# A change to a kernel

A Trainium2 kernel in raw Bass. Each change is traced through the code before it is run; then its result is given, and at the end why.

## The inputs

From the reference program:

~~~python
D_MODEL = 2048
BATCH = 1
SEQ = 256
DEPTH = 1
CHUNK = 64
N_META = 16
HEAD_DIM = 128
SB_HEADS = 8
FOX_HEADS = 8
SB_WIDTH = SB_HEADS * HEAD_DIM
FOX_WIDTH = FOX_HEADS * HEAD_DIM
MIX_WIDTH = SB_WIDTH + FOX_WIDTH
C_IN = 3 * SB_WIDTH + 4 * FOX_WIDTH + FOX_HEADS
Q_BLOCK = 128
PEER_HEADS = 8
PEER_TOPK = 16
N_KEYS = 128
N_EXPERTS = N_KEYS * N_KEYS
D_KEY = 256
PEER_BLOCK = 128
EPS = 1e-6
N_ATTN_HEADS = 8
ATTN_WIDTH = N_ATTN_HEADS * HEAD_DIM
MOBA_BLOCK = 256
MOBA_TOPK = 3
Q_CHUNK = 32
ROPE_THETA = 10000.0
SSM_WIDTH = D_MODEL // 2
SSM_GROUP = 16
SSM_GROUPS = SSM_WIDTH // SSM_GROUP
SSM_STATE = 64
FFN_HIDDEN = 5632
CONV_WIDTH = 3
N_BRANCHES = 2
N_MOD = 6
IN_WIDTH = 3 * ATTN_WIDTH + SSM_WIDTH + N_BRANCHES * D_MODEL
NEG_INF = -1e30
_drawn_inputs = setup_inputs
def setup_inputs(seed=0):
    out = dict(first_inputs(seed))
    for name, value in second_inputs(seed + 1).items():
        if name != "x":
            out[name + "_2"] = value
    return out
def setup_inputs(seed=0):
    import zlib
    import numpy as np
    out = dict(_drawn_inputs(seed))
    spreads = {}
    factors = {'fox_q_gain': 4.75,
     'fox_k_gain': 5.353,
     'sb_out_gain': 2.991,
     'fox_out_gain': 4.491,
     'norm_ffn': 2.714,
     'b_mod_2': 7.94,
     'norm1_g_2': 8.0,
     'q_norm_g_2': 8.0,
     'k_norm_g_2': 8.0,
     'ssm_lambda_re_2': 64.0,
     'ssm_lambda_im_2': 64.0,
     'ssm_log_dt_2': 64.0,
     'ssm_b_re_2': 64.0,
     'ssm_b_im_2': 64.0,
     'ssm_c_re_2': 64.0,
     'ssm_c_im_2': 64.0,
     'w_glu_2': 3.336,
     'b_glu_2': 196.793,
     'norm2_g_2': 8.0,
     'conv_b_2': 33.473}
    for name, (base, spread) in spreads.items():
        noise = np.random.default_rng([zlib.crc32(name.encode()), seed]).standard_normal(out[name].shape)
        drawn = base * np.exp(spread * noise) if base else spread * noise
        out[name] = __import__('jax').numpy.asarray(drawn.astype(out[name].dtype))
    for name, factor in factors.items():
        out[name] = (out[name] * factor).astype(out[name].dtype)
    return out
~~~

## The kernel

This version passes the check below. Parts that the changes do not touch are left out, as marked.

~~~python
from contextlib import ExitStack, contextmanager
import numpy as np
import concourse.bass as bass
from concourse import mybir
F32 = mybir.dt.float32
F32R = mybir.dt.float32r
BF16 = mybir.dt.bfloat16
I32 = mybir.dt.int32
U32 = mybir.dt.uint32
ALU = mybir.AluOpType
ACT = mybir.ActivationFunctionType
AX = mybir.AxisListType
P = 128
SEQ = 256
META = 16
KEYS = META + SEQ
D = 2048
KC = D // P
HEADS = 8
# ... lines 20 to 27 left out
N_SUB = 128
# ... lines 29 to 33 left out
MOD_RING = 4
# ... lines 35 to 46 left out
STREAM = [("w_in", 112), ("w_out", 32), ("w_query", 32), ("peer_u", 256), ("peer_v", 256), ("w_in_2", 128),
          ("w_glu", 8), ("w_attn_br", 16), ("w_ssm_br", 16), ("w_out_2", 32), ("w_up", 176), ("w_down", 88)]
FIRST = {}
_n = 0
for _name, _halves in STREAM:
    FIRST[_name] = _n
# ... lines 53 to 55 left out
class Steps:
    def __init__(self, eng, sem):
        self.eng, self.sem, self.done, self.turn = eng, sem, 0, 0
    def link(self, ins):
        ins.then_inc(self.sem, 1)
        self.done += 1
        self.eng.wait_ge(self.sem, self.turn + self.done)
    @contextmanager
    def loop(self, turns, links, first=0):
# ... lines 65 to 73 left out
def build(nc, d, out):
    ctx = ExitStack()
    with ctx:
        def sb(name, shape, dt=F32):
            return ctx.enter_context(nc.sbuf_tensor(name, shape, dt))
# ... lines 79 to 87 left out
        at_big = -(-nc.sbuf_base // 32) * 32
        big = sb("big", [P, 128 * SEQ])
        ident = sb("ident", [P, P])
# ... lines 91 to 95 left out
        swap = sb("swap", [P, P])
        ramp = sb("ramp", [P, SEQ])
        onecol = sb("onecol", [P, 63])
        at_causal = -(-nc.sbuf_base // 32) * 32
        causal = sb("causal", [P, 2, KEYS])
        vecs = sb("vecs", [P, 240])
# ... lines 102 to 110 stand in the diff
        posi = late[:, 352:608].bitcast(I32)
        lamp = late[:, 608:768].rearrange("p (a b) -> p a b", a=5)
        at_small_t = -(-nc.sbuf_base // 32) * 32
# ... lines 114 to 119 stand in the diff
            for s in shape:
                n *= s
            assert start + n <= 128 * SEQ
            v = big[:, start:start + n]
            if len(shape) == 1:
# ... lines 125 to 143 left out
        fox_P, fox_PT, fox_vn = region(13056, 416), region(13472, 640), region(14112, 384)
        fox_sum, sb_sum = region(14496, SEQ), region(14752, SEQ)
# ... lines 146 to 151 stand in the diff
        modring_mid, modmid = region(16 * KEYS, 2, D), region(12544, D)
        ask_hi = nc.alloc_sbuf_tensor_at("ask_hi", [P, KC, SEQ], F32R, offset=at_big + 4 * 8448)
        ask_lo = nc.alloc_sbuf_tensor_at("ask_lo", [P, KC, SEQ], F32R, offset=at_big + 4 * 14592)
        fox_hi = nc.alloc_sbuf_tensor_at("fox_hi", [P, 8, SEQ], F32R, offset=at_big + 4 * 24320)
        fox_lo = nc.alloc_sbuf_tensor_at("fox_lo", [P, 8, SEQ], F32R, offset=at_big + 4 * 26368)
        hm = region(0, KC, SEQ)
        up_base = small_t[:, 0:2, :].rearrange("p a b -> p (a b)")
        ga = region(0, N_SUB, SEQ)
# ... lines 160 to 170 left out
        rows_bf = nc.alloc_sbuf_tensor_at("rows_bf", [P, 4, P], BF16, offset=at_rstd)
        rows_one = rows_bf[:, :, :]
        cols_three = [nc.alloc_sbuf_tensor_at(f"cols_three_{t}", [P, 3, P], BF16, offset=offset)
                      for t, offset in enumerate((at_causal, at_causal + 768, at_rstd + 4 * KEYS, at_late + 2048))]
        weight_parts = nc.alloc_sbuf_tensor_at("weight_parts", [P, 3, SEQ], BF16, offset=at_scrap)
# ... lines 176 to 181 stand in the diff
        lam_sin, lam_sinh = rstd[:, 1, 0:32], rstd[:, 1, 32:64]
        modring_late = region(0, MOD_RING, D)
# ... lines 184 to 217 left out
        x1_saved, x1_back, x0_again = sem("x1_saved"), sem("x1_back"), sem("x0_again")
# ... lines 219 to 241 left out
        decay_ready, decay_turned, decay_kept = (sem("decay_" + n) for n in "ready turned kept".split())
        head_sum = sem("head_sum")
        head_var = sem("head_var")
        head_rstd = sem("head_rstd")
        head_wide = sem("head_wide")
        qk_ready = sem("qk_ready")
        sb_z, sb_soft, sb_vt, sb_v, sb_log, sb_after, sb_logw, sb_expw, sb_out, sb_free, sb_squared, sb_added, sb_summed = (
            sem("sb_" + n) for n in "z soft vt v log after logw expw out free squared added summed".split())
# ... lines 250 to 252 left out
        ma_staged, ma_scores, ma_v, ma_max, ma_exp, ma_p, ma_pt, ma_ptc, ma_out = (
            sem("ma_" + n) for n in "staged scores v max exp p pt ptc out".split())
# ... lines 255 to 259 left out
        row_ready, best_ready, best_exp, picks_done, picks_turned, picks_ready = (
            sem("pk_" + n) for n in "row best exp done turned ready".split())
        cols_hot, rows_hot, gates_done, gates_used, gelu_used = (
            sem("g_" + n) for n in "cols rows done used gelu".split())
# ... lines 264 to 266 left out
        ang_ready, sin_ready, rot_sq, swapped, rot_done = (sem("r_" + n) for n in "ang sin sq swapped done".split())
# ... lines 268 to 300 left out
        def _(pool):
# ... lines 302 to 373 left out
            pool.wait_ge(stage_lo, N_SUB)
# ... lines 375 to 381 left out
        def _(pe):
# ... lines 383 to 386 left out
            def dense(name, chunk0, width, turns=None, inputs=None):
                first, n = turns or (0, dict(STREAM)[name] // 8)
# ... lines 389 to 398 left out
            def head_sums(of, width, bank):
                for i in range(4):
                    for q in range(4):
                        o = width - of[4 * i + q].shape[-1]
                        last = pe.matmul(PS[32 * q:32 * q + 32, bank, o:width], onecol[:, 31 - i:63 - i], of[4 * i + q],
# ... lines 404 to 415 stand in the diff
                if True:
                    for c in range(4):
                        pe.wait_ge(banks_free, g * 4 + (chunk0 + c + 1))
                        for half in range(2):
                            for kc in range(8):
# ... lines 421 to 427 left out
                                hi, lo = (hhi[:, half * 8:, o:], hlo[:, half * 8:, o:]) if halves is None else halves[half]
# ... lines 429 to 463 left out
            def spread(name, turns, first, staged):
                h0_ = FIRST[name]
                def body(g, opening):
                    for b in range(4):
                        pe.wait_ge(stage_lo, g * 4 + (staged + b + 1))
                        for half in range(2):
                            if opening and b == 0 and half == 1:
                                pe.wait_ge(banks_free, 4 + 336 + 2 * FC)
                            for m in range(8):
                                if m % 4 == 0:
                                    pe.wait_ge(lo_ready, g * 16 + 2 * (RING + h0_ + 2 * b + half) + m // 4 + 1)
                                mm = half * 8 + m
                                at_ = slice(m * P, (m + 1) * P)
                                last = three(PS[:, (mm // 2 + 4) % 8, (mm % 2) * SEQ:(mm % 2 + 1) * SEQ], whi[:, half, at_],
                                             wlo[:, half, at_], hhi[:, b % 2, META:], hlo[:, b % 2, META:],
                                             opening and b == 0 and mm % 2 == 0, False, skip_group_check=True)
                                if m % 4 == 3:
                                    last.then_inc(quarters_used, 1)
                if first:
# ... lines 483 to 491 stand in the diff
                        for half in range(2):
                            for q in range(2):
                                pe.wait_ge(lo_ready, g * 16 + 2 * (RING + h0_ + 2 * b + half) + q + 1)
                                for t in range(2):
                                    o_ = slice(META + t * P, META + (t + 1) * P)
                                    bank = PS[:, t * 4 + half * 2 + q, :]
                                    pe.matmul(bank, hhi[:, b % 2, o_], whi[:, half, quarter(q)], start=opens, stop=False, skip_group_check=True)
                                    pe.matmul(bank, hhi[:, b % 2, o_], wlo[:, half, quarter(q)], start=False, stop=False, skip_group_check=True)
# ... lines 500 to 508 stand in the diff
                                     start=True, stop=True)
# ... lines 510 to 517 left out
            pe.matmul(PS[:, 6, 0:KEYS], ones[:, :], rstd[:, 1, :], start=True, stop=True).then_inc(sums, 1)
            def fox_scores(h):
                pe.wait_ge(qk_ready, 2 * h + 2)
                pe.wait_ge(fa_ptc, 2 * h)
                for t in range(2):
# ... lines 523 to 529 stand in the diff
                for k in range(2):
                    pe.transpose(PS[:, 3, k * P:(k + 1) * P], fox_v[:, h, META + k * P:META + (k + 1) * P], ident[:, :])
                pe.transpose(PS[0:META, 3, 2 * P:3 * P], fox_v[:, h, 0:META], ident[:, :]).then_inc(fa_vt, 1)
# ... lines 533 to 547 left out
            def fox_square_sum():
                pe.wait_ge(fa_added, HEADS - 2)
                pe.matmul(PS[:, 4, SEQ:2 * SEQ], ones[:, :], fox_sum, start=True, stop=False)
                pe.wait_ge(fa_squared, HEADS)
# ... lines 552 to 580 left out
            def sb_square_sum():
                pe.wait_ge(sb_added, HEADS - 2)
                pe.matmul(PS[:, 7, SEQ:2 * SEQ], ones[:, :], sb_sum, start=True, stop=False)
                pe.wait_ge(sb_squared, HEADS)
                pe.matmul(PS[:, 7, SEQ:2 * SEQ], ones[:, :], sb_sq, start=False, stop=True).then_inc(sb_summed, 1)
            def beside_in(c):
# ... lines 587 to 591 left out
                if c == 7:
                    pe.wait_ge(decay_ready, 1)
                    for t in range(2):
                        last = pe.transpose(PS[:, 5, t * HEADS:(t + 1) * HEADS], sumf[:, META + t * P:META + (t + 1) * P],
                                            ident[0:HEADS, 0:HEADS])
                    last.then_inc(decay_turned, 1)
                if c == 16:
                    pe.wait_ge(banks_free, 4 + 16)
                    head_sums([sq16[:, 8 + n, :] if n < 8 else sq16[:, n - 8, META:] for n in range(16)], KEYS, 7)
# ... lines 601 to 608 stand in the diff
                        fox_values(h)
                    if c == f:
# ... lines 611 to 632 left out
            for n in range(KC):
                pe.wait_ge(banks_free, 56 + n + 1)
                for half in range(2):
                    hi, lo = (fox_hi, fox_lo) if half == 0 else (hhi[:, 0:8, META:], hlo[:, 0:8, META:])
# ... lines 637 to 668 left out
            for n in range(6):
                pe.transpose(PS[:, 4 + n // 4, (n % 4) * P:(n % 4 + 1) * P], sel[:, n % 3, n // 3, :],
                             ident[:, :]).then_inc(picks_turned, 1)
# ... lines 672 to 686 left out
            for k in range(4):
                pe.wait_ge(rows_hot, BESIDE + min(k + 1, 2))
                pe.wait_ge(cols_hot, BESIDE + k + 1)
# ... lines 690 to 697 stand in the diff
                    for t in range(2):
# ... lines 699 to 704 stand in the diff
            last.then_inc(sums, 1)
            pe.wait_ge(modw_used, N_MOD * KC + MOD_RING)
# ... lines 707 to 717 left out
            def read_out(n):
# ... lines 719 to 721 left out
                for k, (part, of) in enumerate(((0, ta), (2, tb), (1, q_), (1, p))):
                    for q in range(4):
                        last = pe.matmul(PS[32 * q:32 * q + 32, 6, 0:SEQ], cc[:, part, 4 * n + q, :], of[:, q, :],
                                         start=k == 0, stop=k == 3)
# ... lines 726 to 738 stand in the diff
                pe.wait_ge(qk_ready, 16 + r + 1)
# ... lines 740 to 833 left out
        def _(sc):
# ... lines 835 to 843 left out
            def copy_out(name, chunk0, tiles, at, dst, func, width):
                with sc.Fori(0, tiles // 4) as g:
                    for k in range(4):
                        split(g, FIRST[name] + 2 * at, 2 * k + 2)
                        sc.wait_ge(quarters_used, g * 16 + 2 * (PAIRS + FIRST[name] + 2 * (at + k + 1)))
                        f(dst(g * 4 + (at + k)), PS[:, k, 0:width], func).then_inc(banks_free, 1)
            def copy_squares(name, dst, squares_to, width, turns=(0, 4)):
                with sc.Fori(*turns) as g:
                    for k in range(4):
                        split(g, FIRST[name], 2 * k + 2)
# ... lines 854 to 861 stand in the diff
                    for k in range(4):
                        split(g, FIRST[name], 2 * k + 2)
            def split_input(n, src, base, group, o, shift=None):
                for k in range(src.shape[1] // group):
                    sc.wait_ge(in_f32, n + k + 1)
                    if shift is not None:
# ... lines 868 to 873 left out
            def spread_in(name, turns, of, staged, last, lead=0, of_lead=None, beside=None):
                def body(g, end, of, to=None):
                    for k in range(4):
                        if not (end and k == 3):
                            sc.wait_ge(quarters_used, g * 16 + 2 * (PAIRS + FIRST[name] + 2 * k))
                            f(hhi[:, (k + 1) % 2, META:], to if to is not None and k == 3 else of(g * 4 + (k + 1)),
                              ACT.Copy).then_inc(stage_hi, 1)
                        if not (end and last and k == 3):
                            split(g, FIRST[name], 2 * k + 2)
                if lead:
                    f(hhi[:, 0, META:], of_lead(0), ACT.Copy).then_inc(stage_hi, 1)
                    with sc.Fori(0, lead - 1) as g:
                        body(g, False, of_lead)
                    body(lead - 1, False, of_lead, of(4 * lead))
                    sc.wait_ge(stage_lo, 4 * lead)
                    sc.dma_start(x2[:, :, :], d["x1"]).then_inc(x1_back, 16)
                if beside is not None:
                    for g in range(lead, 9):
                        body(g, False, of)
                        beside(g)
                    lead = 9
                with sc.Fori(lead, turns - 1) as g:
                    body(g, False, of)
                body(turns - 1, True, of)
            def root(n):
                sc.wait_ge(var_ready, n)
                f(rstd[:, 0, :], rstd[:, 0, :], ACT.Sqrt).then_inc(rstd_ready, 1)
# ... lines 901 to 911 left out
            def split_quarter(m, q):
                if q == 0:
                    sc.wait_ge(raw_in[m % RING], 16 * (m // RING + 1))
                sc.wait_ge(quarters_used, 2 * m + q + 1)
                f(whi[:, m % PAIRS, quarter(q)], raw[:, m % RING, quarter(q)], ACT.Copy).then_inc(hi_ready, 1)
            def split_half(m):
                for q in range(2):
                    split_quarter(m, q)
            def beside_in(c):
                if c == 5:
                    sc.wait_ge(flog_in, 1)
                    s.link(f(logt, logf, ACT.Abs))
# ... lines 924 to 930 stand in the diff
                for h in range(HEADS):
# ... lines 932 to 968 left out
                if c == 49:
                    sc.wait_ge(mvar, 1)
                    f(rstd[:, 0, 0:SEQ], rstd[:, 0, 0:SEQ], ACT.Sqrt).then_inc(mrstd, 1)
                if c == 53:
# ... lines 973 to 975 left out
                    f(rstd[:, 1, 0:SEQ], rstd[:, 1, 0:SEQ], ACT.Sqrt).then_inc(mrstd, 1)
# ... lines 977 to 1029 left out
            def gelus(g, start, k):
                split(g, FIRST["peer_u"] + 2 * start, 2 * k + 2)
                sc.wait_ge(quarters_used, g * 16 + 2 * (PAIRS + FIRST["peer_u"] + 2 * (start + k + 1)))
                f(ga[:, g * 4 + (start + k), :], PS[:, k, 0:SEQ], ACT.Gelu).then_inc(banks_free, 1)
# ... lines 1034 to 1054 left out
            for c in range(GATED, N_SUB):
# ... lines 1056 to 1068 left out
                f(ga[:, c, 4 * b:], PS[:, c % 4, 4 * b:SEQ], ACT.Gelu).then_inc(banks_free, 1)
            sc.wait_ge(quarters_used, 2 * (PAIRS + FIRST["peer_v"]))
# ... lines 1071 to 1077 left out
            def state_steps(g):
# ... lines 1079 to 1086 left out
                elif g == 7:
                    sc.wait_ge(lam_b, 1)
# ... lines 1089 to 1102 stand in the diff
                if n >= 2 and at == 0:
                    sc.wait_ge(s5_x, n - 1)
# ... lines 1105 to 1157 left out
            for c in range(64):
                beside_in_2(c)
                for at in range(4):
# ... lines 1161 to 1167 stand in the diff
                if c == 48:
                    sc.wait_ge(s5_y, 8)
# ... lines 1170 to 1206 left out
            f(early[:, 0, :, SEQ:SEQ + 2], mod[:, 48:64].unsqueeze(2).to_broadcast([P, KC, 2]), ACT.Copy).then_inc(early_hi, 1)
# ... lines 1208 to 1266 left out
        def _(dv):
# ... lines 1268 to 1273 left out
            def split(g, first, n):
                for k in range(2):
                    m = first + n + k
                    for q in range(2):
                        dv.wait_ge(hi_ready, g * 16 + (2 * m + q + 1))
                        dv.tensor_tensor(wlo[:, m % PAIRS, quarter(q)], raw[:, m % RING, quarter(q)],
                                         whi[:, m % PAIRS, quarter(q)], ALU.subtract).then_inc(lo_ready, 1)
# ... lines 1281 to 1284 left out
            def split_input(n, src, base, group, o):
                for k in range(src.shape[1] // group):
                    dv.wait_ge(in_hi, n + k + 1)
                    where = slice(base + k * group, base + (k + 1) * group)
                    dv.tensor_tensor(hlo[:, where, o:], src[:, k * group:(k + 1) * group, :], hhi[:, where, o:],
                                     ALU.subtract).then_inc(in_ready, 1)
            def spread_in(name, turns, of, staged, last, lead=0, of_lead=None, beside=None):
                def body(g, end, of, to=None, beside=None):
                    for k in range(4):
                        if not (end and k == 3):
                            dv.wait_ge(stage_hi, g * 4 + (staged + k + 2))
                            dv.tensor_tensor(hlo[:, (k + 1) % 2, META:],
                                             to if to is not None and k == 3 else of(g * 4 + (k + 1)), hhi[:, (k + 1) % 2, META:],
                                             ALU.subtract).then_inc(stage_lo, 1)
                        if not (end and last and k == 3):
                            split(g, FIRST[name], 2 * k + 2)
                        if beside is not None:
                            beside(g, k)
                if lead:
                    dv.wait_ge(stage_hi, staged + 1)
                    dv.tensor_tensor(hlo[:, 0, META:], of_lead(0), hhi[:, 0, META:], ALU.subtract).then_inc(stage_lo, 1)
                    with dv.Fori(0, lead - 1) as g:
                        body(g, False, of_lead)
                    body(lead - 1, False, of_lead, of(4 * lead))
                if beside is not None:
                    for g in range(lead, turns - 1):
                        body(g, False, of, None, beside)
                else:
                    with dv.Fori(lead, turns - 1) as g:
                        body(g, False, of)
                body(turns - 1, True, of)
            def normalise(turn, width, x, h, group0, gain, shift=None, bank=7):
                o = KEYS - width
                dv.wait_ge(sums, turn)
                link(dv.tensor_scalar(rstd[:, 1, 0:width], PS[:, bank, 0:width], 1.0 / D, EPS, ALU.mult, ALU.add))
                dv.reciprocal(rstd[:, 0, 0:width], rstd[:, 1, 0:width]).then_inc(var_ready, 1)
                def first_split(k):
                    m, q = k // 2, k % 2
                    dv.wait_ge(hi_ready, 2 * m + q + 1)
                    dv.tensor_tensor(wlo[:, m, quarter(q)], raw[:, m, quarter(q)], whi[:, m, quarter(q)],
                                     ALU.subtract).then_inc(lo_ready, 1)
                if turn == 1:
                    first_split(0)
                dv.wait_ge(rstd_ready, turn)
                def low(k):
                    dv.wait_ge(in_hi, group0 + k + 1)
                    if shift is None:
                        dv.tensor_tensor(hlo[:, 4 * k:4 * k + 4, o:], h[:, 4 * k:4 * k + 4, :], hhi[:, 4 * k:4 * k + 4, o:],
                                         ALU.subtract).then_inc(in_ready, 1)
# ... lines 1334 to 1337 left out
                for k in range(4):
# ... lines 1339 to 1341 left out
                    if turn == 1 and k < 3:
                        first_split(k + 1)
                    if k > 0:
                        low(k - 1)
                low(3)
            def head_variance(turn, width, bank=4):
# ... lines 1348 to 1353 stand in the diff
            def reduce_angle(ang, num):
# ... lines 1355 to 1361 left out
            link(dv.memset(rstd[:, :, :], 1.0))
# ... lines 1363 to 1366 left out
            for n, one in enumerate((s5_gel, ma_free, ma_free, rot_done, act_ready)):
# ... lines 1368 to 1373 stand in the diff
            vec = lambda c: vecs[:, c:c + 1]
            dv.wait_ge(sums_by_four, 1)
            dv.tensor_scalar(rstd[:, 1, :], PS[:, 7, 0:KEYS], 1.0 / 32, None, ALU.mult).then_inc(sums_kept, 1)
            normalise(1, KEYS, x0, h0, 0, lambda c: vec(V_MIX + c), None, 6)
            dv.wait_ge(c_ready, 1)
            def accumulate(part, kc, acc, row):
# ... lines 1380 to 1386 left out
            def split_quarter(m, q):
                dv.wait_ge(hi_ready, 2 * m + q + 1)
                dv.tensor_tensor(wlo[:, m % PAIRS, quarter(q)], raw[:, m % RING, quarter(q)],
                                 whi[:, m % PAIRS, quarter(q)], ALU.subtract).then_inc(lo_ready, 1)
# ... lines 1391 to 1393 left out
            def one_variance(part, of):
                link(dv.tensor_scalar(rstd[:, part, 0:SEQ], of, 1.0 / 1024, EPS, ALU.mult, ALU.add))
                dv.reciprocal(rstd[:, part, 0:SEQ], rstd[:, part, 0:SEQ]).then_inc(mvar, 1)
            def fox_mask(h):
                first, second = fox_P[:, 0:META + P], fox_P[:, META + P:]
# ... lines 1399 to 1405 left out
            def fox_weigh(h):
                first, second = fox_P[:, 0:META + P], fox_P[:, META + P:]
# ... lines 1408 to 1423 left out
            def beside_in(c):
# ... lines 1425 to 1427 left out
                if c == 4:
                    dv.wait_ge(flog, 1)
                    dv.tensor_scalar(logf, PS[0:HEADS, 5, 0:KEYS], vecs[0:HEADS, V_BF:V_BF + 1], None, ALU.add).then_inc(flog_in, 1)
                    dv.tensor_scalar(vec(V_QG), vec(V_QG), SCALE, None, ALU.mult)
                if c == 6:
# ... lines 1433 to 1439 stand in the diff
                    link(dv.tensor_scalar(cap, seen, -1.0, None, ALU.add))
                    dv.tensor_scalar(cap, cap, 1e30, None, ALU.mult)
                if c == 9:
                    dv.memset(sb_k[:, :, KEYS:], 0.0)
# ... lines 1444 to 1449 stand in the diff
                    head_scale(2 * h + 1, 7, fox_k[:, h, :], vec(V_KG))
                for h in range(HEADS):
# ... lines 1452 to 1480 left out
                if c in (54, 55):
                    if c == 54:
                        dv.wait_ge(in_hi, SPLITS["h"] + 1)
                        dv.tensor_tensor(fox_lo[:, 0:4, :], fox_y[:, 0:4, :], fox_hi[:, 0:4, :], ALU.subtract).then_inc(in_ready, 1)
# ... lines 1485 to 1503 left out
            dv.tensor_tensor(fox_lo[:, 7, :], fox_y[:, 7, :], fox_hi[:, 7, :], ALU.subtract).then_inc(in_ready, 3)
            split_half(113)
            dv.wait_ge(x0_again, 16)
            def ask_low_tile(c):
                dv.wait_ge(ask_high, c + 1)
                dv.scalar_tensor_tensor(ask_lo[:, c, :], xT[:, c, META:], vec(V_FFN + c), ask_hi[:, c, :],
                                        ALU.mult, ALU.subtract).then_inc(ask_low, 1)
# ... lines 1511 to 1522 left out
            def low_tiles(k):
                dv.wait_ge(in_hi, SPLITS["merged"] + k + 1)
                tiles = slice(4 * k, 4 * k + 4)
                dv.tensor_tensor(hlo[:, tiles, META:], hm[:, tiles, :], hhi[:, tiles, META:], ALU.subtract).then_inc(in_ready, 1)
# ... lines 1527 to 1530 left out
            for c in range(KC):
                split_half(FIRST["w_query"] + 2 * c + 2)
                if c == 1:
                    dv.wait_ge(sums, 2)
                    link(dv.tensor_scalar(rstd[:, 1, 0:SEQ], PS[:, 7, 0:SEQ], 1.0 / D, EPS, ALU.mult, ALU.add))
                    dv.reciprocal(rstd[:, 0, 0:SEQ], rstd[:, 1, 0:SEQ]).then_inc(var_ready, 1)
# ... lines 1537 to 1552 left out
            def low(u, n):
# ... lines 1554 to 1650 left out
            def gate_late(c):
                n = 4 * (c - GATED)
                dv.wait_ge(gates_used, 4 + c - GATED)
                dv.tensor_tensor(ga[:, c, 0:n], ga[:, c, 0:n], late_gelu[:, 0:n], ALU.mult).then_inc(gelu_used, 1)
# ... lines 1655 to 1665 left out
            dv.wait_ge(quarters_used, 2 * (PAIRS + FIRST["peer_v"]))
# ... lines 1667 to 1685 left out
            def beside_values(g, k):
# ... lines 1687 to 1713 left out
                if 14 <= g < 30 and k < 3:
                    part, kc = divmod(3 * (g - 14) + k, KC)
                    acc, row = modlate[:, part, :], modring_late[:, kc % MOD_RING, :]
# ... lines 1717 to 1719 left out
                    if kc == 0:
                        i = dv.tensor_scalar(acc, row, small[:, 8:9], None, ALU.mult)
# ... lines 1722 to 1738 stand in the diff
            def coefficients(c):
                if c == 1:
# ... lines 1741 to 1751 left out
            def turns_left(n):
                sin, cos = s5_sin[n % 2], s5_cos[n % 2]
                dv.wait_ge(s5_raw, n + 1)
                dv.scalar_tensor_tensor(sin, cos, -ROUND, sin, ALU.add, ALU.subtract).then_inc(s5_angr, 1)
# ... lines 1756 to 1804 left out
            def head_scale_two(r):
                dv.wait_ge(head_wide, 16 + r + 1)
# ... lines 1807 to 1829 left out
            def weigh_heads(g):
# ... lines 1831 to 1833 left out
                dv.tensor_tensor(Pm, Pm, st[:, 12:16].unsqueeze(2).to_broadcast([P, 4, SEQ]), ALU.mult).then_inc(ma_p, 1)
# ... lines 1835 to 1837 left out
            def beside_in_2(c):
# ... lines 1839 to 1851 left out
                if c == 8:
                    dv.wait_ge(mod_summed, 20 + 6)
                    n = MOD_FIRST * KC
                    dv.tensor_tensor(mod[:, n:], PS[:, 7, 0:n], vecs[:, V_BMOD + n:V_BMOD + N_MOD * KC],
# ... lines 1856 to 1861 stand in the diff
                    output(7)
# ... lines 1863 to 1874 left out
                if c == 59:
                    dv.wait_ge(in_hi, SPLITS["h3"] + 1)
                    dv.tensor_tensor(ysl[:, :, :], p2[:, 24:32, :], ysh[:, :, :], ALU.subtract).then_inc(in_ready, 1)
# ... lines 1878 to 1890 left out
            for k in range(16):
# ... lines 1892 to 1897 left out
                if k in (6, 7):
                    part = slice(4 * (k - 6), 4 * (k - 6) + 4)
                    dv.wait_ge(in_hi, SPLITS["ya"] + k - 5)
                    dv.tensor_tensor(hlo[:, part, META:], p2[:, 24 + 4 * (k - 6):28 + 4 * (k - 6), :], hhi[:, part, META:],
                                     ALU.subtract).then_inc(in_ready, 1)
# ... lines 1903 to 1906 left out
            def merged_low(q):
                hi, lo = (t[:, 8 + 4 * q:12 + 4 * q, META:] if q < 2 else m[:, 4 * q - 8:4 * q - 4, :]
                          for t, m in ((hhi, mhi), (hlo, mlo)))
                dv.wait_ge(in_hi, SPLITS["ys"] + q + 1)
                dv.tensor_tensor(lo, h2b[:, 4 * q:4 * q + 4, :], hi, ALU.subtract).then_inc(in_ready, 1)
# ... lines 1912 to 1931 left out
            dv.tensor_tensor(early[:, 1, :, SEQ:SEQ + 2], mod[:, 48:64].unsqueeze(2).to_broadcast([P, KC, 2]),
                             early[:, 0, :, SEQ:SEQ + 2], ALU.subtract).then_inc(early_lo, 1)
            def early_low(c):
                dv.wait_ge(early_hi, c + 2)
                dv.scalar_tensor_tensor(early[:, 1, c, 0:SEQ], x2[:, c, :], gmod[:, c:c + 1], early[:, 0, c, 0:SEQ],
                                        ALU.mult, ALU.subtract).then_inc(early_lo, 1)
# ... lines 1938 to 1947 left out
            def scaled(n):
                dv.wait_ge(quarters_used, 2 * (PAIRS + FIRST["w_up"] + 2 * (n + 1)))
                dv.tensor_copy(up_base[:, n:n + 1], PS[:, n % 4, SEQ:SEQ + 1])
                dv.tensor_tensor(PS[:, n % 4, 0:SEQ], PS[:, n % 4, 0:SEQ], rstd[:, 0, 0:SEQ], ALU.mult).then_inc(up_scaled, 1)
# ... lines 1952 to 2038 left out
    half = P // 2
# ... lines 2040 to 2094 left out
~~~

## The check

Each version is built for the chip and then run in the instruction-level simulator with its race detector on. The run must end, and the outputs must be finite and agree with the reference within bounds. A version can fail by a data race, a semaphore race, a deadlock, NaN or inf, wrong values, a read of memory that it has not written, or a refusal by the build. The simulator fills memory that was never written with NaN and refuses most reads of bytes that still belong to an earlier tile. The race detector takes semaphore waits and drains, with what follows from them, as order. Queue order serves between TensorE's matmuls and transposes, except in the row-tile case below; on another engine it does not order a compute instruction's write after an earlier compute instruction's read, whatever the distance. It also counts as data races, when nothing orders them, two engines on one PSUM bank and 32-partition quadrant, reads included; two matmuls from different row tiles of one tiling mode into one bank and quadrant; and two Pool instructions in which different Q7 cores both read or both write the same 16 partitions, the cores being counted from each operand's start partition. A wait on an engine's compute instruction covers its earlier compute instructions. Most reads of SBUF or PSUM bytes last written under another tensor's name are refused, padding included.

## Change 1, to the kernel above

~~~diff
--- before.py
+++ after.py
@@ -102,9 +102,11 @@
         mod = sb("mod", [P, N_MOD * KC])
         gmod = sb("gmod", [P, KC])
         at_rstd = -(-nc.sbuf_base // 32) * 32
+        at_rstd_2 = -(-nc.sbuf_base // 32) * 32 + 4 * KEYS
         rstd = sb("rstd", [P, 2, KEYS])
         small = sb("small", [P, 44])
         at_late = -(-nc.sbuf_base // 32) * 32
+        at_late_2 = -(-nc.sbuf_base // 32) * 32
         late = sb("late", [P, 768])
         picked = late[:, :].rearrange("p (a b) -> p a b", a=3)
         convw = late[:, 0:352].rearrange("p (a b) -> p a b", a=4)
@@ -114,6 +116,7 @@
         small_t = sb("small_t", [P, 10, 16])
         small2 = sb("small2", [P, 2, 32])
         idx = sb("idx", [P, 3, 16], U32)
+        head_rows = sb("head_rows", [P, 24], F32R)
         PS = ctx.enter_context(nc.psum_tensor("PS", [P, 8, 512], F32))
         def region(start, *shape):
             n = 1
@@ -146,6 +149,10 @@
         logf, logt, sumf, negf = (big[0:HEADS, 17408 + k * KEYS:17408 + (k + 1) * KEYS] for k in range(4))
         f_tok = region(18496, 2, HEADS)
         cap = region(18528, 416)
+        decay_hi, decay_lo = (nc.alloc_sbuf_tensor_at(f"decay_{n}", [HEADS, KEYS], F32R, offset=at_big + 4 * (17408 + k * KEYS))
+                              for k, n in enumerate(("hi", "lo")))
+        spread_hi, spread_lo = (nc.alloc_sbuf_tensor_at(f"spread_{n}", [P, KEYS], F32R, offset=at_big + 4 * (18944 + k * KEYS))
+                                for k, n in enumerate(("hi", "lo")))
         seen = late[:, 0:416]
         modacc = region(19968, MOD_EARLY, D)
         modring = region(24320, MOD_RING, D)
@@ -176,6 +183,8 @@
         late_gelu = nc.alloc_sbuf_tensor_at("late_gelu", [P, 240], F32, offset=at_small_t)
         rows_end = arena[:, 1088:3136].rearrange("p (b t i) -> p b t i", b=4, t=4)
         cols_end = arena[:, 5440:7488].rearrange("p (b t i) -> p b t i", b=4, t=4)
+        spread_hi_2 = nc.alloc_sbuf_tensor_at("spread_hi_2", [P, SEQ], F32R, offset=at_rstd_2)
+        spread_lo_2 = nc.alloc_sbuf_tensor_at("spread_lo_2", [P, SEQ], F32R, offset=at_late_2 + 4 * 352)
         p2 = region(0, 64, SEQ)
         B2 = 64 * SEQ
         lam_t = [rstd[:, 0, 32 * k:32 * k + 32] for k in range(4)]
@@ -404,12 +413,12 @@
                                          start=i == 0, stop=i == 3)
                 last.then_inc(head_sum, 1)
             def spread_of(n):
-                row = 32 * (n % 4) + n // 4
-                return ident[:, row:row + 1].to_broadcast([P, P])
-            def head_spread(n, bank, of):
-                pe.wait_ge(head_rstd, 1)
-                pe.matmul(PS[:, bank, 0:of.shape[-1]], spread_of(n), of,
-                          start=True, stop=True).then_inc(head_wide, 1)
+                return head_rows[:, n:n + 1].to_broadcast([P, P])
+            def head_spread(n, bank, first):
+                pe.wait_ge(head_rstd, 2)
+                out = PS[:, bank, 0:KEYS - first]
+                pe.matmul(out, spread_of(n), spread_hi[:, first:], start=True, stop=False)
+                pe.matmul(out, spread_of(n), spread_lo[:, first:], start=False, stop=True).then_inc(head_wide, 1)
             def dense_turn(name, chunk0, width, g, after=None, inputs=None, halves=None, shift=0, tiles=None):
                 h0_ = FIRST[name]
                 o = KEYS - width
@@ -483,9 +492,9 @@
                     body(0, True)
                 with pe.Fori(1 if first else 0, turns) as g:
                     body(g, False)
-            def spread_tokens(name, turns, staged):
+            def spread_tokens(name, turns, staged, closing):
                 h0_ = FIRST[name]
-                def body(g, opening):
+                def body(g, opening, after=None):
                     for b in range(4):
                         opens = opening and b == 0
                         pe.wait_ge(stage_lo, g * 4 + (staged + b + 1))
@@ -500,9 +509,12 @@
                                     last = pe.matmul(bank, hlo[:, b % 2, o_], whi[:, half, quarter(q)], start=False,
                                                      stop=False, skip_group_check=True)
                                 last.then_inc(quarters_used, 1)
+                                if after is not None and b == 3:
+                                    after(2 * half + q)
                 body(0, True)
-                with pe.Fori(1, turns) as g:
+                with pe.Fori(1, turns - 1) as g:
                     body(g, False)
+                body(turns - 1, False, closing)
             def sum_mod(acc, n0, n1, at, bank=6):
                 for n in range(n0, n1):
                     last = pe.matmul(PS[:, bank, at + n:at + n + 1], acc[:, n * P:(n + 1) * P], ones[:, 0:1],
@@ -523,7 +535,9 @@
                     n = META + P if t == 0 else KEYS
                     z = PS[:, 2, 0:n] if t == 0 else PS[:, 2, META + P:META + P + n]
                     pe.matmul(z, fox_q[:, h, META + t * P:META + (t + 1) * P], fox_k[:, h, 0:n], start=True, stop=False)
-                    last = pe.matmul(z, ident[0:HEADS, h:h + 1].to_broadcast([HEADS, P]), negf[:, 0:n], start=False, stop=True)
+                    row = head_rows[0:HEADS, 16 + h:17 + h].to_broadcast([HEADS, P])
+                    pe.matmul(z, row, decay_hi[:, 0:n], start=False, stop=False)
+                    last = pe.matmul(z, row, decay_lo[:, 0:n], start=False, stop=True)
                 last.then_inc(fa_scores, 1)
             def fox_values_turned(h):
                 pe.wait_ge(banks_free, 4 + 16 + h + 1)
@@ -601,8 +615,8 @@
                 if 18 <= c < 26:
                     h = c - 18
                     pe.wait_ge(qk_ready, 2 * h)
-                    head_spread(8 + h, 6, rstd[:, 0, META:KEYS])
-                    head_spread(h, 7, rstd[:, 0, 0:KEYS])
+                    head_spread(8 + h, 6, META)
+                    head_spread(h, 7, 0)
                 for h in range(HEADS):
                     f, b = FOX_AT + 3 * h, SB_AT + 3 * h
                     if c == f + 3:
@@ -690,8 +704,7 @@
                 pe.wait_ge(gates_used, BESIDE + k + 1)
                 gate_sums(4 + k, rows_end[:, k, :, :], cols_end[:, k, :, :])
             pe.wait_ge(gates_used, 4 + SEQ // 4)
-            spread_tokens("peer_v", N_SUB // 4, 0)
-            for q in range(4):
+            def turn_sums(q):
                 pe.wait_ge(acc_copied_a, q + 1)
                 pe.wait_ge(acc_copied_v, q + 1)
                 for c in range(4 * q, 4 * q + 4):
@@ -699,6 +712,12 @@
                         last = pe.transpose(PS[:, (c // 2 % 2) * 4 + q, (c % 2) * SEQ + t * P:(c % 2) * SEQ + (t + 1) * P],
                                             acc_t[:, t, c * P:(c + 1) * P], ident[:, :])
                 last.then_inc(acc_turned, 1)
+            def turn_sums_behind(done):
+                if done > 0:
+                    turn_sums(done - 1)
+                if done == 3:
+                    turn_sums(3)
+            spread_tokens("peer_v", N_SUB // 4, 0, turn_sums_behind)
             for c in range(KC):
                 pe.wait_ge(squares_pv, c // 4 + 1)
                 last = pe.matmul(PS[:, 0, 0:SEQ], ones[:, :], sqb[:, c, :], start=c == 0, stop=c == KC - 1)
@@ -726,13 +745,14 @@
                 last.then_inc(s5_y, 1)
             def spread_two(r):
                 if r == 0:
-                    pe.wait_ge(head_rstd, 2)
+                    pe.wait_ge(head_rstd, 4)
                 else:
                     pe.wait_ge(qk_ready, 16 + r)
                 for k in range(2):
                     n = QK_ROUNDS[r] + k
-                    last = pe.matmul(PS[:, 7, k * SEQ:(k + 1) * SEQ], spread_of(n),
-                                     rstd[:, 0, 0:SEQ], start=True, stop=True)
+                    out = PS[:, 7, k * SEQ:(k + 1) * SEQ]
+                    pe.matmul(out, spread_of(n), spread_hi_2[:, :], start=True, stop=False)
+                    last = pe.matmul(out, spread_of(n), spread_lo_2[:, :], start=False, stop=True)
                 last.then_inc(head_wide, 1)
             def swap_two(r):
                 pe.wait_ge(causal_again, 2)
@@ -854,8 +874,9 @@
                         sc.wait_ge(quarters_used, g * 16 + 2 * (PAIRS + FIRST[name] + 2 * (k + 1)))
                         f(dst(g * 4 + k), PS[:, k, 0:width], ACT.Copy)
                         f(squares_to(g * 4 + k), PS[:, k, 0:width], ACT.Square).then_inc(banks_free, 1)
-            def head_root(turn, width):
+            def head_root(turn, width, high):
                 sc.wait_ge(head_var, turn + 1)
+                f(high, rstd[:, 0, 0:width], ACT.Sqrt)
                 f(rstd[:, 0, 0:width], rstd[:, 0, 0:width], ACT.Sqrt).then_inc(head_rstd, 1)
             def split_only(name, tiles):
                 with sc.Fori(0, tiles // 4) as g:
@@ -924,7 +945,7 @@
                     s.link(f(logt, logt, ACT.Exp, scale=-1.0))
                     f(logt, logt, ACT.Ln, bias=1.0).then_inc(flog_ln, 1)
                 if c == 18:
-                    head_root(0, KEYS)
+                    head_root(0, KEYS, spread_hi[:, :])
                 if c == 34:
                     sc.wait_ge(modw_used, MOD_EARLY * KC + MOD_RING)
                     sc.dma_start(xT[:, :, :], d["x"]).then_inc(x0_again, 16)
@@ -1089,14 +1110,26 @@
                     f(lamp[:, 3, :], lamp[:, 3, :], ACT.Exp).then_inc(lam_c, 1)
                     f(lam_sin, lamp[:, 4, :], ACT.Sin).then_inc(lam_c, 1)
                     f(lam_sinh, lamp[:, 4, :], ACT.Sin, scale=0.5).then_inc(lam_c, 1)
-            spread_in("peer_v", N_SUB // 4, lambda j: ga[:, j - 16, :], 0, False, 4, lambda j: ga[:, j + 112, :], state_steps)
+            spread_in("peer_v", N_SUB // 4, lambda j: ga[:, j - 16, :], 0, True, 4, lambda j: ga[:, j + 112, :], state_steps)
             sc.wait_ge(modw_used, N_MOD * KC + MOD_RING)
-            for q in range(4):
+            def sums_out(q):
                 sc.wait_ge(quarters_used, 2 * (PAIRS + FIRST["w_in_2"]) - 3 + q)
                 f(acc_t[:, 0, q * 512:(q + 1) * 512], PS[:, q, :], ACT.Copy).then_inc(acc_copied_a, 1)
-            for q in range(4):
+            def square_four(q):
                 sc.wait_ge(x2_ready, q + 1)
                 f(sqb[:, 4 * q:4 * q + 4, :], x2[:, 4 * q:4 * q + 4, :], ACT.Square).then_inc(squares_pv, 1)
+            sums_out(0)
+            split_quarter(FIRST["w_in_2"], 0)
+            sums_out(1)
+            split_quarter(FIRST["w_in_2"], 1)
+            sums_out(2)
+            split_quarter(FIRST["w_in_2"] + 1, 0)
+            square_four(0)
+            sums_out(3)
+            split_quarter(FIRST["w_in_2"] + 1, 1)
+            square_four(1)
+            square_four(2)
+            square_four(3)
             root(3)
             split_input(SPLITS["h2"], h2b, 0, 4, META, lambda c: mod[:, c:c + 1])
             def turns(n, at):
@@ -1161,7 +1194,7 @@
                     split_quarter(FIRST["w_in_2"] + 2 * c + 2 + at // 2, at % 2)
                     between(c, at)
                 if c == 28:
-                    head_root(1, SEQ)
+                    head_root(1, SEQ, spread_hi_2[:, :])
                 sc.wait_ge(quarters_used, 2 * (PAIRS + FIRST["w_in_2"] + 2 * (c + 1)))
                 if c == 8:
                     sc.wait_ge(mod_summed, 20 + 6)
@@ -1348,6 +1381,9 @@
                 dv.wait_ge(head_sum, turn + 1)
                 link(dv.tensor_scalar(rstd[:, 1, 0:width], PS[:, bank, 0:width], 1.0 / P, EPS, ALU.mult, ALU.add))
                 dv.reciprocal(rstd[:, 0, 0:width], rstd[:, 1, 0:width]).then_inc(head_var, 1)
+            def head_low(turn, width, high, low):
+                dv.wait_ge(head_rstd, 2 * turn + 1)
+                dv.tensor_tensor(low, rstd[:, 0, 0:width], high, ALU.subtract).then_inc(head_rstd, 1)
             def head_scale(n, bank, of, gain):
                 dv.wait_ge(head_wide, n + 1)
                 dv.scalar_tensor_tensor(of, of, gain, PS[:, bank, 0:of.shape[-1]], ALU.mult, ALU.mult).then_inc(qk_ready, 1)
@@ -1368,6 +1404,8 @@
                 dv.memset(gmod[:, n:n + 1], 0.0).then_inc(one, 1)
             dv.memset(small[:, 29:30], 0.0).then_inc(consts_ready, 1)
             dv.wait_ge(consts_ready, 2)
+            dv.tensor_copy(head_rows[:, 0:16].rearrange("p (r q) -> p r q", q=4), ident[:, :].rearrange("p (q r) -> p r q", q=4)[:, 0:4, :])
+            dv.tensor_copy(head_rows[:, 16:24], ident[:, 0:HEADS])
             dv.wait_ge(vecs_in, 32)
             for g in range(4):
                 dv.wait_ge(x_in[g], 16)
@@ -1433,7 +1471,9 @@
                     dv.wait_ge(flog_ln, 1)
                     link(dv.scalar_tensor_tensor(logf, logf, 0.0, logt, ALU.min, ALU.subtract))
                     link(dv.tensor_tensor_scan(sumf, ones[0:HEADS, 0:1].to_broadcast([HEADS, KEYS]), logf, 0.0, ALU.mult, ALU.add))
-                    dv.tensor_scalar(negf, sumf, -1.0, None, ALU.mult).then_inc(decay_ready, 1)
+                    link(dv.tensor_scalar(negf, sumf, -1.0, None, ALU.mult))
+                    link(dv.tensor_copy(decay_hi[:, :], negf))
+                    dv.tensor_tensor(decay_lo[:, :], negf, decay_hi[:, :], ALU.subtract).then_inc(decay_ready, 1)
                 if c == 8:
                     dv.wait_ge(decay_turned, 1)
                     dv.tensor_copy(f_tok, PS[:, 5, 0:2 * HEADS].rearrange("p (a b) -> p a b", a=2))
@@ -1444,6 +1484,8 @@
                     link(dv.memset(sb_v_[:, :, KEYS:], 0.0))
                 if c == 17:
                     head_variance(0, KEYS, 7)
+                if c == 18:
+                    head_low(0, KEYS, spread_hi[:, :], spread_lo[:, :])
                 if 19 <= c < 27:
                     h = c - 19
                     head_scale(2 * h, 6, fox_q[:, h, META:], vec(V_QG))
@@ -1722,17 +1764,29 @@
                     else:
                         i = dv.scalar_tensor_tensor(acc, row, small[:, 8 + kc:9 + kc], acc, ALU.mult, ALU.add)
                     i.then_inc(modw_used, 1)
-            spread_in("peer_v", N_SUB // 4, lambda j: ga[:, j - 16, :], 0, False, 4, lambda j: ga[:, j + 112, :], beside_values)
-            for q in range(4):
+            spread_in("peer_v", N_SUB // 4, lambda j: ga[:, j - 16, :], 0, True, 4, lambda j: ga[:, j + 112, :], beside_values)
+            def sums_out(q):
                 dv.wait_ge(quarters_used, 2 * (PAIRS + FIRST["w_in_2"]) - 3 + q)
                 move(acc_t[:, 1, q * 512:(q + 1) * 512], PS[:, 4 + q, :]).then_inc(acc_copied_v, 1)
-            dv.wait_ge(x1_back, 16)
-            for q in range(4):
+            def add_four(q):
                 dv.wait_ge(acc_turned, q + 1)
                 for a in range(2):
                     part = x2[:, 4 * q + 2 * a:4 * q + 2 * a + 2, :]
                     i = dv.tensor_tensor(part, part, PS[:, 4 * a + q, :].rearrange("p (b t) -> p b t", b=2), ALU.add)
                 i.then_inc(x2_ready, 1)
+            sums_out(0)
+            split_quarter(FIRST["w_in_2"], 0)
+            sums_out(1)
+            split_quarter(FIRST["w_in_2"], 1)
+            dv.wait_ge(x1_back, 16)
+            add_four(0)
+            sums_out(2)
+            split_quarter(FIRST["w_in_2"] + 1, 0)
+            add_four(1)
+            sums_out(3)
+            add_four(2)
+            add_four(3)
+            split_quarter(FIRST["w_in_2"] + 1, 1)
             normalise(3, SEQ, x2, h2b, SPLITS["h2"], lambda c: gmod[:, c:c + 1], lambda c: mod[:, c:c + 1], 0)
             across = lambda v: v.unsqueeze(2).to_broadcast([P, 32, 32])
             cr, ci = cst[:, 0, :, :], cst[:, 1, :, :]
@@ -1856,6 +1910,8 @@
                                      ALU.add).then_inc(mod_added, 1)
                 if c == 28:
                     head_variance(1, SEQ, 7)
+                if c == 29:
+                    head_low(1, SEQ, spread_hi_2[:, :], spread_lo_2[:, :])
                 if c >= 31 and c % 2 == 1 and c < 47:
                     head_scale_two((c - 31) // 2)
                 if c == 47:
~~~

### Trace

1. Hunks in the diff's order.
- Offsets `at_rstd_2`, `at_late_2`.
- New `head_rows` [P, 24] F32R.
- `decay_hi`/`decay_lo` at big 17408 and 17680, on 8 partitions. `spread_hi`/`spread_lo` at big 18944 and 19216.
- `spread_hi_2` over row 1 of `rstd`; `spread_lo_2` over late 352:608.
- PE: `spread_of`/`head_spread` use `head_rows` and a hi/lo pair, and wait `head_rstd` 2.
- PE: `spread_tokens` gains `closing` and its last turn is unrolled.
- PE: `fox_scores` uses three matmuls into bank 2.
- PE: `turn_sums` moves behind the last four quarters of peer_v. `spread_two` waits `head_rstd` 4 and writes bank 7.
- ACT: `head_root` gains a first Sqrt into `high`, called at c 18 and c 28. `spread_in` takes last=True; sums, weight splits and squares interleave.
- DVE: `head_low` increments `head_rstd` at c 18 and c 29. `head_rows` is filled, the decay is split, and the end of peer_v is interleaved.

2. Are the new columns the right ones? `spread_of(n)` formerly took ident column 32*(n%4)+n//4. The copy stores ident column 32q+r at position 4r+q. For n=0, r=0 and q=0 give column 0; for n=5, r=1 and q=1 give column 33; for n=15, r=3 and q=3 give column 99. The old formula gives 0, 33 and 99. Columns 16..23 are ident 0..7, matching `ident[0:HEADS, h:h+1]`. PE first reads them behind `head_rstd` 2, which is raised by a DVE instruction later than the copies, and that wait covers the earlier ones. The writer of ident and its increment of `consts_ready` are left out.

3. Decay pair. `decay_hi` covers logf (17408..17680) and `decay_lo` covers logt (17680..17952). The last reader of logt is the `ALU.min` instruction, which is linked. The last reader of logf is the scan, also linked. negf is now linked before `decay_hi` reads it, and `decay_hi` is linked before the subtract reads it. `decay_ready` rises on the subtract. negf at 18224 and sumf at 17952 stay untouched. The values are sound, because hi+lo restores negf and both products use a 0/1 row.

4. Placement of the spread pair. cap is 18528..18944, `spread_hi` 18944..19216, `spread_lo` 19216..19488, and modacc starts at 19968. There is no overlap with a printed region. Turn 1: `spread_hi_2` starts 1088 bytes into `rstd`, exactly row 1. Its former content is read by the reciprocal that raises `head_var`, and `head_root` waits for that. `spread_lo_2` takes 352..608, the bytes of `posi`; the last reader of posi is left out, so nothing is concluded there.

5. Semaphore `head_rstd` has two incrementers. Turn 0: ACT raises it to 1, DVE waits 1 and raises it to 2, PE waits 2. Turn 1: ACT waits `head_var` 2, which DVE raises only after its own earlier increment, then makes it 3; DVE waits 3 and makes it 4; PE waits 4. Each increment is ordered behind the last, so no wait can be met by a different one.

6. Inside `head_root`:
`sc.wait_ge(head_var, turn + 1)`
`f(high, rstd[:, 0, 0:width], ACT.Sqrt)`
`f(rstd[:, 0, 0:width], rstd[:, 0, 0:width], ACT.Sqrt).then_inc(head_rstd, 1)`
The first activation reads `rstd[:, 0, 0:272]` at c 18. The second writes the same bytes in place. What orders that write after the first one's read? Nothing printed stands between them: the first has no increment, and ACT does no wait. Does `f` itself wait? Its body is left out, but elsewhere dependent calls are wrapped, as in `s.link(f(logt, logf, ACT.Abs))`, and `f(...)` returns an instruction that takes `then_inc`, so `f` is a bare activation. The Trainium skill's PSUM page calls ScalarE's queue strict FIFO, but the check takes only waits and drains as order here: off TensorE, queue order does not place a write after an earlier read at any distance. The pair is therefore unordered.

7. Could some other chain order them? The only semaphore the second instruction sits behind is `head_var`, already met before the first one issues. DVE's `head_low` comes after the second. No path runs from completion of the first to the start of the second. The same pair repeats at c 28 with width 256. By contrast, the old `head_root` had one in-place instruction and no such partner. `copy_squares` issues two activations on one source too, but both only read it.

8. `head_low`: DVE waits for the second Sqrt, which covers the first as an earlier ACT instruction. It then reads rstd row 0 and `high` and writes `low`. The value of low is full minus rounded, as intended. `head_spread(8+h, 6, META)` gives an output width of 272-16=256 as before; `head_spread(h, 7, 0)` gives 272. Each pair starts once and stops once in its bank.

9. The peer_v tail, for deadlock. Let T = 2*(PAIRS+FIRST["w_in_2"]). The last four quarters bring `quarters_used` to T-3, T-2, T-1 and T. ACT's and DVE's `sums_out(q)` wait T-3+q. PE calls `turn_sums(0)` after T-2, `turn_sums(1)` after T-1, then `turn_sums(2)` and `turn_sums(3)` after T. Weight quarter m,q waits 2m+q+1; with two pair slots (the constant is left out) that is T-3 to T for the four.
ACT's `square_four(0)` needs `add_four(0)`, which needs `turn_sums(0)`, which needs only `sums_out(0)` of both. DVE's `add_four(0)` comes after its `sums_out(0)`, and `add_four(1)` comes after both `sums_out(1)`. `sums_out(3)` on DVE follows `add_four(1)`, whose producer `turn_sums(1)` does not need it. No cycle forms.

10. Banks there. Quarter (half, q) fills banks 2*half+q and 4+2*half+q. `turn_sums(q)` writes banks q and 4+q, both already copied by ACT and DVE. While PE works on banks 2 and 6, DVE adds from 0 and 4, so they stay apart. With last=True the final split of m = F and F+1 is omitted on both engines, and the four `split_quarter` calls replace exactly those halves, so hi and lo counts are kept. Whether `sqb` shares bytes with `acc_t` is left out.

11. Weighing. The columns, decay split, head semaphore and tail handshake hold as printed. The unordered pair in `head_root` is met on every schedule: ACT reads `rstd[:, 0]`, then overwrites it with no wait between. The values would probably be right in queue order, so the race detector should be what objects, first at c 18. The forecast is a data race on the SBUF bytes of `rstd` row 0.

Verdict before the run: it fails with a data race (chance of passing: 13 in 100).

### Result

The version passed the check.

## Why change 1 passed

A near version read memory that it had not written, or went out of bounds:

~~~text
RuntimeError: Attempt to read data for sbuf tensor head_rows (id: 28) accessed memory that's potentially conflicting with
  - late_gelu_65 (line 183, 
~~~

From that version to this one:

~~~diff
--- before.py
+++ after.py
@@ -116,6 +116,6 @@
         small_t = sb("small_t", [P, 10, 16])
         small2 = sb("small2", [P, 2, 32])
+        idx = sb("idx", [P, 3, 16], U32)
         head_rows = sb("head_rows", [P, 24], F32R)
-        idx = sb("idx", [P, 3, 16], U32)
         PS = ctx.enter_context(nc.psum_tensor("PS", [P, 8, 512], F32))
         def region(start, *shape):
~~~

The easiest place to break is where `head_rows` sits. `late_gelu` is allocated by address at `at_small_t`, as [P, 240] F32, so it covers bytes 0 to 960 from there. `small_t` takes 640 bytes and `small2` 256, so the next tensor starts at 896.

In this version that is `idx`, 192 bytes, up to 1088. `head_rows` follows at 1088, outside `late_gelu`.

The near version swaps the two lines. `head_rows` then occupies 896 to 992, and its first 64 bytes lie under `late_gelu`. Those are columns 0 to 15, exactly the ones `spread_of(n)` reads. They are filled once, at the start, and are needed again in `spread_two`, after the late gelus. The message names `head_rows` against `late_gelu_65`; the reading instruction is not printed, but it is likely a matmul of `spread_two`. The line that prevents this is `idx = sb("idx", [P, 3, 16], U32)` standing before `head_rows`.

The refusal rule, bytes last written under another name, comes from the check. The overlap comes from the code. On a chip the overwritten columns would probably give wrong head scales (not run).

The decay order, the `head_rstd` counts and the tail handshake hold as steps 3, 5 and 9 trace them.

The trace in hindsight. The forecast drawn from step 6 went wrong. It took `f(high, rstd[:, 0, 0:width], ACT.Sqrt)` followed by the in-place Sqrt as a certain race, treating `f` as a bare activation without its definition. A returned instruction that takes `then_inc` does not show that `f` does no waiting. Step 7's "No path runs from completion of the first to the start of the second" rests on the same assumption. Step 11 then called the race "met on every schedule".

The run reported none. Taken literally, the check's rule on a write after an earlier read would object to two bare activations, so either `f` adds order or the rule does not reach this pair; the pass does not say which. The Trainium skill's PSUM page gives ScalarE's queue as strict FIFO, which does not settle the detector.

Step 4's "no overlap with a printed region" is also false as written: `ga = region(0, N_SUB, SEQ)` is printed and covers all of `big`, `spread_hi` and `spread_lo` included, so their lifetimes had to be compared. Step 2 checked only the values and first writer of `head_rows`, not how long they must survive. No step set `at_small_t`, 640 + 256 and the 960 bytes of `late_gelu` against the new tensor; the printed shapes show that it clears by 128 bytes. The numbers T-3 to T in step 9 stand.

To carry over. When a constant tensor is added among small tensors that a later tensor allocated by offset overlays, add up the bytes from that offset and compare them with the constant's last read. Do not call a race certain when it rests on an assumed helper body.
